# A change to a kernel

A Trainium2 kernel in raw Bass. Each change is traced through the code before it is run; then its result is given, and at the end why.

## The inputs

From the reference program:

~~~python
D_MODEL = 1024
BATCH = 1
SEQ = 256
DEPTH = 1
HEAD_DIM = 64
DILATED_GROUPS = ((128, 1), (512, 4), (2048, 16))
N_DIL = len(DILATED_GROUPS)
HEADS_PER_GROUP = 8
N_ATTN_HEADS = N_DIL * HEADS_PER_GROUP
ATTN_WIDTH = N_ATTN_HEADS * HEAD_DIM
ATTN_OUT_WIDTH = HEADS_PER_GROUP * HEAD_DIM
ATTN_BLOCK = 128
N_REL_BUCKETS = 32
REL_MAX_DISTANCE = 2048
D_INNER = 2 * D_MODEL
SSM_HEAD_DIM = 64
N_SSM_HEADS = D_INNER // SSM_HEAD_DIM
N_SSM_GROUPS = 4
HEADS_PER_SSM_GROUP = N_SSM_HEADS // N_SSM_GROUPS
D_STATE = 128
CONV_WIDTH = 4
SSD_CHUNK = 128
XBC_WIDTH = D_INNER + 2 * N_SSM_GROUPS * D_STATE
N_BRANCHES = 2
D_FF = -(-8 * D_MODEL // (3 * 256)) * 256
IN_PROJ_WIDTH = 3 * ATTN_WIDTH + D_INNER + XBC_WIDTH + N_SSM_HEADS + N_BRANCHES * D_MODEL
EPS = 1e-6
DEPTH_2 = 4
GRID_W = 64
CTX_LEN = 256
N_MIXERS = 3
D_FF_2 = 4 * D_MODEL
GLA_HEADS = 4
GLA_KEY_DIM = D_MODEL // 2
GLA_VAL_DIM = D_MODEL
GLA_DK = GLA_KEY_DIM // GLA_HEADS
GLA_DV = GLA_VAL_DIM // GLA_HEADS
def setup_inputs(seed=0):
    out = dict(first_inputs(seed))
    for name, value in second_inputs(seed + 1).items():
        if name != "x":
            out[name + "_2"] = value
    return out
def setup_inputs(seed=0):
    import zlib
    import numpy as np
    out = dict(_drawn_inputs(seed))
    spreads = {}
    factors = {'norm1_w': 2.782,
     'conv_b': 3.427,
     'ssm_norm_w': 4.72,
     'norm2_w': 3.795,
     'g_norm_mix_2': 5.091,
     'g_norm_mlp_2': 3.401,
     'gla_b_g_2': 4.261,
     'gla_g_head_2': 8.0,
     'conv_b_pw1_2': 43.289,
     'conv_b_dw_2': 37.326,
     'conv_ln_g_2': 43.538,
     'conv_ln_b_2': 178.795,
     'conv_b_pw2_2': 64.0,
     'attn_g_q_2': 28.379,
     'attn_g_k_2': 25.991,
     'd_skip': 2.9}
    for name, (base, spread) in spreads.items():
        noise = np.random.default_rng([zlib.crc32(name.encode()), seed]).standard_normal(out[name].shape)
        drawn = base * np.exp(spread * noise) if base else spread * noise
        out[name] = __import__('jax').numpy.asarray(drawn.astype(out[name].dtype))
    for name, factor in factors.items():
        out[name] = (out[name] * factor).astype(out[name].dtype)
    return out
~~~

## The kernel

This version passes the check below. Parts that the changes do not touch are left out, as marked.

~~~python
from contextlib import ExitStack
import numpy as np
import concourse.bass as bass
from concourse import mybir
F32 = mybir.dt.float32
F32R = mybir.dt.float32r
ALU = mybir.AluOpType
ACT = mybir.ActivationFunctionType
AX = mybir.AxisListType
P = 128
D = 1024
KC = D // P
S = 256
# ... lines 14 to 17 left out
RAW = 4
SPL = 2
MODU = 24
GAPM = 2
# ... lines 22 to 27 left out
HD = 64
GROUP_HEADS = 8
# ... lines 30 to 41 left out
FC = FF // P
XC = XBC // P
LAYERS = 4
FF2 = 4 * D
GH = 4
DV = 256
GCH = 64
TAPS = 31
# ... lines 50 to 53 left out
def layout(items):
    at, n = {}, 0
    for name, w in items:
        at[name] = (n, w)
        n += w
    return at, n
VEC, NVEC = layout([
    ("norm1", KC), ("norm2", KC), ("final", KC), ("conv_w", 4 * XC), ("conv_b", XC), ("dskip", DI // P),
# ... lines 62 to 68 stand in the diff
    c = np.zeros((P, NCST), np.float32)
    def put(name, a):
# ... lines 71 to 105 left out
    half = HD // 2
# ... lines 107 to 117 left out
        self.eng, self.sems, self.n = eng, sems, {}
    def value(self, key):
        return self.n.get(key, 0)
    def next(self, name, k=1, key=None):
        key = key or "w " + name
        self.n[key] = self.n.get(key, 0) + k
        return self.sems[name], self.value(key)
    def made(self, name, k=1):
        self.n["m " + name] = self.n.get("m " + name, 0) + k
        return self.sems[name], k
    def answered(self, made, taken):
        return self.sems[taken], self.value("m " + made)
    def own(self, name):
        return self.sems[name], self.value("m " + name)
# ... lines 132 to 138 stand in the diff
    "turned_taken", "values_ready",
    "y_gated", "gates_used", "dt_abs", "dt_log", "dta_ready", "sums_ready", "xs_turned", "xs_taken", "b_turned", "b_taken",
# ... lines 141 to 147 stand in the diff
def unit_plan():
    u = []
    def run(what, n):
        u.extend((what, k) for k in range(n))
# ... lines 152 to 211 left out
    if what in ("q", "k", "v"):
# ... lines 213 to 222 left out
def mod_first(layer, m):
    return 18 if m >= 18 else 0
def mod_last(layer, m):
    return m in (17, MODU - 1)
G1W = 48
def used(what):
    rows = {"attn_branch": 4, ("ffn_out", 2): FC - 2 * KC}.get(what, KC)
# ... lines 230 to 233 left out
def places(ring):
    split = [p for p, (what, k) in enumerate(ring) if not is_mod(what)]
    plain = [p for p, (what, k) in enumerate(ring) if is_mod(what)]
    at = {}
    for n, p in enumerate(split):
        what, k = ring[p]
# ... lines 240 to 248 left out
    b.vec = sb(ctx, "vec", [P, NVEC])
# ... lines 250 to 254 left out
    b.part = [sb(ctx, f"part{i}", [P, T2]) for i in range(4)]
    b.rstd = sb(ctx, "rstd", [P, T2])
    b.cond = sb(ctx, "cond", [P, KC, 32 + COND])
    b.modrow = sb(ctx, "modrow", [P, UC])
    b.mod = [sb(ctx, f"mod{i}", [P, 2 * MODC]) for i in range(2)]
    b.modg = [sb(ctx, f"modg{i}", [P, 2 * KC * 2]) for i in range(2)]
    b.sg = [sb(ctx, f"sg{i}", [P, T2]) for i in range(2)]
    b.small = sb(ctx, "small", [P, 64])
    with ExitStack() as one:
        b.xn1 = [sb(one, f"xn1{n}", [P, KC, S], F32R) for n in ("hi", "lo")]
# ... lines 265 to 304 left out
        b.go = sb(st, "go", [P, 4, DV])
# ... lines 306 to 324 left out
    b.bank = [ctx.enter_context(nc.psum_tensor(f"bank{i}", [P, 512], F32)) for i in range(8)]
# ... lines 326 to 334 left out
def turns_of_first():
    return sum(len(turned_groups(qt)) for _, qt in PAIRS)
# ... lines 337 to 339 left out
def chunks_of(n):
# ... lines 341 to 346 stand in the diff
    if n < 6:
        return b.sg[n - 4][:].rearrange("p (a t) -> p a t", t=S)
# ... lines 349 to 383 left out
def loads(nc, b, dram, R, sp):
# ... lines 385 to 388 left out
    sp.dma_start(b.vec[:, 0:KC], dram["vec"][:, 0:KC]).then_inc(R.sems["first_loaded"], 16)
    wall, ring = dram["wall"], dram["ring"]
    split, plain, at = places(ring)
# ... lines 392 to 396 left out
                sp.wait_ge(R.sems["mod_rows"], plain.index(before) + 1)
            else:
                sp.wait_ge(R.sems["lo_ready"], split.index(before) + 1)
# ... lines 400 to 404 left out
                sp.wait_ge(R.sems["chunk_taken"], 2 * at[("mlp_in", block[0][1] - 1), 0] + 2)
            if n >= 2:
                sp.wait_ge(R.sems["mod_multiplied"], n - 1)
# ... lines 408 to 410 left out
            sp.dma_start(b.vec[:, KC:NVEC], dram["vec"][:, KC:NVEC]).then_inc(R.sems["params_loaded"], 16)
# ... lines 412 to 422 left out
def products(nc, b, R, pe, ring):
    mm = nc.tensor.matmul
    g = {"chunks": 0, "unit": 0, "norms": 0, "mods": 0}
    split, plain, at = places(ring)
    bank = b.bank
    cst = lambda name: b.cst[:, CST[name][0]:CST[name][0] + CST[name][1]]
    ident, ones, tri = cst("ident"), cst("ones"), cst("tri")
    def three(out, w, x, first, last):
        (wh, wl), (xh, xl) = w, x
        mm(out, wh, xh, start=first, stop=False)
# ... lines 433 to 441 stand in the diff
                pe.wait_ge(*R.next("chunk_taken", both))
            out = bank[2 * s + c]
            if not tokens_out:
# ... lines 445 to 450 stand in the diff
                tiles = t // P // 2
                for a in range(tiles):
                    o = (c * tiles + a) * P
                    for k in range(kc):
                        last = three(out[:, a * UC:(a + 1) * UC], [h[:, k0 + k, o:o + P] for h in x],
                                     [w[s][:, k, :] for w in (b.whi, b.wlo)], k == 0, k == kc - 1)
            last.then_inc(*R.made("chunk_ready", both))
            g["chunks"] += both
            if between and c == 0:
                between()
        g["unit"] += 1
    def first_units(x, tokens, kc=KC, tail=4, single=False):
        columns = [(n, c) for n in range(2) for c in range(1 if single and not n else 2)]
        made = lambda n: 2 if single and not n else 1
# ... lines 465 to 491 left out
            pe.wait_ge(R.sems["chunk_taken"], g["chunks"] - 1)
# ... lines 493 to 501 left out
    def mods(layer, n, bank_of_sums, first):
        for _ in range(n):
            m = g["mods"]
            pos = plain[m]
            assert ring[pos] == (("mod", layer), m - plain_blocks(layer))
            w = b.raw[pos % RAW]
            if m == 0:
                pe.wait_ge(R.sems["cond_ready"], 1)
            place, size, groups = together(m)
            if m > plain_blocks(layer) + first:
                if place == 0:
                    mod_sums(m - 1, layer, bank_of_sums)
            elif m:
                pe.wait_ge(*R.next("mod_taken"))
            pe.wait_ge(R.sems[f"raw_loaded{pos % RAW}"], 16 * (pos // RAW + 1))
            for kk in range(KC):
                strip = 32 * (kk % 4)
                last = mm(bank_of_sums[strip:strip + 32, 0:UC], b.cond[:, kk, COND - 2 * place:COND - 2 * place + 32],
                          w[:, kk, :], start=(place == 0 and kk < 4), stop=(place == size - 1 and kk >= 4))
            last.then_inc(*R.made("mod_rows"))
            g["mods"] += 1
    def mod_sums(m, layer, bank_of_sums):
        place, size, groups = together(m)
        assert place == size - 1
        pe.wait_ge(R.sems["mod_rows_taken"], groups + 1)
        o = UC + 4 * (m - place - plain_blocks(layer))
        out = bank_of_sums[:, o:o + 4 * size].rearrange("p (m c s) -> p m c s", c=2, s=2)
        for c in range(2):
            last = mm(out[:, :, c, :], b.modrow[:, c * P:(c + 1) * P], cst("stripe")[:, 0:2 * size], start=True, stop=True)
        last.then_inc(*R.made("mod_ready"))
    def group_sums(n):
        done = R.value("m group_summed")
        pe.wait_ge(R.sems["mod_multiplied"], VGROUP * (done + 1))
        pe.wait_ge(R.sems["group_rows"], done // VGROUPS)
# ... lines 536 to 540 left out
    def group_turn():
        pe.wait_ge(*R.next("group_rows"))
        pe.wait_ge(*R.next("mod_taken"))
# ... lines 544 to 546 left out
        last.then_inc(*R.made("group_ready"))
    def stage(n, x, t, fresh=False, beside=None, between=None, ahead=0, **kw):
        for k in range(n):
            what, number = ring[split[g["unit"] - max(ahead - k, 0)]]
            if k >= ahead:
                unit(x, t, fresh=fresh and k == 0, between=between and (lambda: between(k)), **kw)
            if beside:
                beside(k)
# ... lines 555 to 562 stand in the diff
                group_sums(m // VSTEP - 1)
            if layer < LAYERS - 1 and m == VSPAN + 1:
                group_turn()
    def keep_on(n, out):
        for _ in range(n):
            mm(out[:, :], ones, cst("restart"), start=True, stop=True)
    def norm_sum(t, n=KC, within=None):
# ... lines 570 to 573 left out
        mm(bank[4][:, 0:t], ones, b.part[2][:, 0:t], start=True, stop=False)
        if within:
# ... lines 576 to 588 stand in the diff
    for gr in range(NG):
        last = mm(bank[(4, 6, 7)[gr]][0:GROUP_HEADS, 0:384], b.relb[:, gr * GROUP_HEADS:(gr + 1) * GROUP_HEADS],
                  b.rel[:, 0:384], start=True, stop=True)
    last.then_inc(*R.made("rel_rows"))
    stage(6, b.xn1, S)
    stage(6, b.xn1, S, tokens_out=True)
    pe.wait_ge(R.sems["chunk_taken"], 2 * at["z"])
    pe.wait_ge(R.sems["mod_taken"], 1)
    def beside(before):
        for k in range(8):
            s = g["unit"] % SPL
            pe.wait_ge(*R.next("lo_ready"))
# ... lines 601 to 614 left out
        for _ in range(n):
# ... lines 616 to 621 left out
        for odd, gr, o, col in PIECES:
# ... lines 623 to 631 left out
    def values(n):
# ... lines 633 to 635 left out
            pe.wait_ge(R.sems["part_ready"], KC + j)
        tiles = [(gr, kt) for gr in range(NG) for kt in range(qt + 1)]
        for i, (gr, kt) in enumerate(tiles):
            for odd in range(2):
                base, col = HD * odd, (gr * GROUP_HEADS + 2 * j + odd) * HD
# ... lines 641 to 683 left out
    stage(4, b.ao, S, kc=4, fresh=True)
    stage(12, b.xn1, S)
    stage(1, b.xn1, S, tokens_out=True)
    pe.wait_ge(R.sems["chunk_taken"], 2 * at["gates"])
# ... lines 688 to 736 left out
        last = mm(bank[6][:, ct * 64 + 32:ct * 64 + 64], ones, b.dt[:, 2, ct, :], start=True, stop=True)
    last.then_inc(*R.made("sums_ready"))
    for gr in range(SSM_G):
        last = nc.tensor.transpose(bank[7][:, gr * P:(gr + 1) * P], b.bc[:, gr, 0:P], ident)
# ... lines 741 to 770 left out
    stage(1, b.big, S, fresh=True)
    group_sum(3)
    stage(3, b.big, S)
    stage(4, b.big, S, k0=KC, fresh=True)
    stage(4, b.big, S, fresh=True)
# ... lines 776 to 778 left out
        stage(n, b.xn1, S, fresh=(p == 0))
        stage(4, b.big, S, kc=n, fresh=True)
# ... lines 781 to 793 left out
    def gla(i, t):
        last_layer = i == LAYERS - 1
        gate_bank, turn_bank, o_bank = bank[4], bank[5], bank[6:8]
# ... lines 797 to 829 left out
        pe.wait_ge(R.sems["chunk_taken"], 2 * at[("gla_qk", i // 3)])
        stage(2, b.xn, asked(i), beside=first_gates, ahead=1)
        stage(2, b.xn, T2)
        stage(4, b.xn, T2, tokens_out=True, beside=first_weights)
        for _ in slow_unit(b.xn, t):
            pass
        pe.wait_ge(R.sems["chunk_taken"], 2 * at[("gla_r", i // 3)])
# ... lines 837 to 891 left out
        pe.wait_ge(R.sems["chunk_taken"], 2 * at[("gla_out", i // 3)])
# ... lines 893 to 902 left out
            pe.wait_ge(R.sems["chunk_taken"], 2 * (at["pw1"] + k + 1))
# ... lines 904 to 925 left out
        stage(8, b.xn, T2, between=join_before, beside=depthwise_before, ahead=2)
# ... lines 927 to 942 left out
        for _ in first_units(b.xn, (T2, T2)):
# ... lines 944 to 1003 left out
                pe.wait_ge(R.sems["part_lo"], parts_before + j - 1)
# ... lines 1005 to 1013 left out
            pe.wait_ge(R.sems["chunk_taken"], 2 * at["att_v"])
# ... lines 1015 to 1017 left out
        stage(2, b.xn, T2, beside=heads_before, ahead=2)
        stage(3, b.xn, T2, beside=lambda k: heads_before(2 + k))
        stage(1, b.xn, T2, tokens_out=True, between=heads_and_scores)
# ... lines 1021 to 1031 left out
                pe.wait_ge(R.sems["chunk_taken"], 2 * at["att_out"])
# ... lines 1033 to 1040 left out
        stage(4, b.xn, T2, fresh=True)
# ... lines 1042 to 1074 left out
def splits_and_functions(nc, b, R, act, ring):
    fn = nc.scalar.activation
    g = {"unit": 0, "taken": 0, "part": 0}
    blocks, plain, at = places(ring)
    bank = b.bank
    def tables():
        nc.scalar.preload_act_table_set("natural_log_exp_and_others")
    def split():
        u = g["unit"]
        pos = blocks[u]
        act.wait_ge(R.sems[f"raw_loaded{pos % RAW}"], 16 * (pos // RAW + 1))
        if u >= SPL:
            act.wait_ge(*R.next("chunk_ready", 2, "hl_free"))
        rows, cols = used(ring[pos][0])
        nc.scalar.copy(b.whi[u % SPL][:, rows, cols], b.raw[pos % RAW][:, rows, cols]).then_inc(*R.made("hi_ready"))
        g["unit"] += 1
    def split_half(half):
        u = g["unit"]
        pos = blocks[u]
# ... lines 1094 to 1100 stand in the diff
    def part(dst, src=None, width=None, by_chunk=None):
        if by_chunk is None:
            act.wait_ge(*R.next("part_ready"))
        else:
            act.wait_ge(R.sems["chunk_taken"], by_chunk)
        src = b.part[g["part"] % 4][:, 0:width] if src is None else src
        nc.scalar.copy(dst, src).then_inc(*R.made("part_hi"))
        g["part"] += 1
    def chunk():
        act.wait_ge(*R.next("chunk_ready", 1, "evac"))
    def room():
        act.wait_ge(R.sems["chunk_taken"], R.value("evac") + (-2))
    def stage(n, body=None, last=False, ahead=False, skip=-1, made=0):
        for k in range(n):
            if not (last and k == n - 1) and not (ahead and k == (1 if n > 1 else -1)) and k != skip and k >= made:
                split()
            if body is None:
                R.n["evac"] = R.n.get("evac", 0) + 2
            else:
                body(k)
            g["taken"] += 1
# ... lines 1122 to 1127 left out
    def taken_squares(t, half=True, tabled=False):
# ... lines 1129 to 1135 left out
                act.wait_ge(R.sems["chunk_taken"], R.value("evac"))
                square(2 * k + c, b.x[:, 2 * k + c, 0:t], t)
        return body
    def rstd(t, width, ahead=True):
# ... lines 1140 to 1143 left out
    def rstd_of(t, width):
        act.wait_ge(*R.next("sum_ready"))
        fn(b.rstd[:, 0:t], bank[4][:, 0:t], ACT.Ln, bias=b.small[:, 63:64], scale=1.0 / width) \
            .then_inc(*R.made("stat_read"))
        act.wait_ge(*R.own("stat_read"))
        fn(b.rstd[:, 0:t], b.rstd[:, 0:t], ACT.Exp, scale=-0.5).then_inc(*R.made("rstd_ready"))
# ... lines 1150 to 1163 stand in the diff
    fn(b.small[:, 0:16], b.vec[:, cv:cv + 16], ACT.Sigmoid).then_inc(*R.made("gate_ready"))
    stage(18)
    def z_column(c):
        chunk()
        nc.scalar.copy(b.z[:, 2 * (g["taken"] - at["z"]) + c, :], bank[2 + c][:, 0:S]).then_inc(*R.made("fill_taken"))
    def copy_normaliser():
        act.wait_ge(*R.next("norm_ready"))
        nc.scalar.copy(b.sg[0][:, 0:S], bank[5][:, S:T2]).then_inc(*R.made("norm_copied"))
    tables()
    for n, (j, qt) in enumerate(PAIRS):
# ... lines 1174 to 1176 left out
        for odd in range(2):
            col = 2 * (n % 2) + odd
# ... lines 1179 to 1221 left out
    fn(ab, ab, ACT.Exp, scale=-1.0).then_inc(*R.made("act_step"))
    act.wait_ge(*R.own("act_step"))
    fn(ab, ab, ACT.Ln, bias=1.0).then_inc(*R.made("dt_log"))
# ... lines 1225 to 1251 left out
        fn(r, r, ACT.Exp, scale=-0.5).then_inc(*R.made("rstd_ready"))
# ... lines 1253 to 1302 left out
    stage(8, branches, made=2)
    for c in range(6, KC):
        part(b.big[0][:, c, :], width=S)
    stage(4, taken_squares(S, half=False))
    tables()
    rstd(S, D, ahead=False)
# ... lines 1309 to 1317 left out
        fn(dst, src, ACT.Ln, bias=bias, scale=1.0 / D).then_inc(*R.made(taken))
        act.wait_ge(*R.own(taken))
        return fn(dst, dst, ACT.Exp, scale=-0.5)
# ... lines 1321 to 1326 left out
            act.wait_ge(R.sems["chunk_taken"], R.value("evac"))
# ... lines 1328 to 1375 left out
    def gla(i, t):
        last_layer = i == LAYERS - 1
# ... lines 1378 to 1385 left out
        def decays(h, d):
# ... lines 1387 to 1391 left out
            fn(z, z, ACT.Exp, scale=1.0 / 16).then_inc(*R.made("kd_exp"))
        def turned(h, d):
            act.wait_ge(*R.next("kdt_ready"))
            nc.scalar.copy(turned_keys(b, h, d), bank[5][:].rearrange("p (a t) -> p a t", t=P)) \
                .then_inc(*R.made("kdt_taken"))
        def output_norm(h, half):
            act.wait_ge(*R.next("o_ready"))
            at = 4 * h + 2 * half
            for tt in range(2):
                fn(b.modrow[:], bank[6 + half][:, tt * DV:(tt + 1) * DV], ACT.Square,
                   accum_out=b.small[:, at + tt:at + tt + 1]).then_inc(*R.made("act_step"))
                act.wait_ge(*R.own("act_step"))
            fn(b.small[:, 16 + at:18 + at], b.small[:, at:at + 2], ACT.Ln, bias=b.small[:, 63:64], scale=1.0 / DV) \
# ... lines 1405 to 1411 stand in the diff
        def gated_parts(c, n, waits):
            for fc in range(c, c + n):
                act.wait_ge(*R.next("ot_taken", waits if fc == c else 1))
                nc.scalar.copy(b.xn[0][:, fc, 0:t], b.silu[:, fc, 0:t]).then_inc(*R.made("part_hi"))
# ... lines 1416 to 1426 left out
        stage(1, ahead=True)
        stage(4, beside_qk, skip=0)
# ... lines 1429 to 1433 left out
        for h in range(GH):
            ahead = h + 1 < GH
            tables()
            if h:
                output_norm(h - 1, 0)
# ... lines 1439 to 1447 stand in the diff
            if ahead:
                log_gate(h + 1, 1)
                decays(h + 1, 1)
# ... lines 1451 to 1457 stand in the diff
        output_norm(GH - 1, 0)
        gated_parts(6, 2, 1 if last_layer else 3)
        stage(4, taken_squares(t, half=not last_layer), ahead=True)
    def conv():
        def glu(k):
# ... lines 1463 to 1468 left out
            fn(b.sg[0][:], bank_of(1)[:], ACT.Sigmoid, bias=b.vec[:, bg:bg + 1]).then_inc(*R.made("gate_ready"))
# ... lines 1470 to 1479 left out
        stage(8, glu, ahead=True)
# ... lines 1481 to 1486 left out
        act.wait_ge(R.sems["part_lo"], R.value("m part_hi"))
# ... lines 1488 to 1497 left out
                act.wait_ge(R.sems["part_lo"], R.value("m part_hi") + (-3))
# ... lines 1499 to 1504 left out
        stage(4, taken_squares(T2, tabled=True), ahead=True)
    def attention():
# ... lines 1507 to 1520 left out
                act.wait_ge(R.sems["chunk_taken"], R.value("evac"))
                fn(b.part[n][:], b.aqk[:, c, :], ACT.Square).then_inc(*R.made("head_squares"))
        def exponent(n):
# ... lines 1524 to 1528 left out
            for odd in range(2):
                col = 2 * (n % 2) + odd
# ... lines 1531 to 1536 left out
        stage(2, head_squares, ahead=True)
# ... lines 1538 to 1561 left out
        rstd(t, D, ahead=paired(i, 1))
# ... lines 1563 to 1574 left out
def halves_and_mixes(nc, b, R, pool, ring, dram):
    tt = nc.gpsimd.tensor_tensor
    g = {"part": 0}
    split, plain, at = places(ring)
    def part(hi, lo, src=None, width=None):
# ... lines 1580 to 1583 left out
    def sum_squares(t, n=KC):
        total = b.part[2][:, 0:t]
        for c in range(1, n - 1):
            pool.wait_ge(*R.next("square_ready", 2 if c == 1 else 1))
# ... lines 1588 to 1591 left out
        R.next("square_ready")
    def parts_elsewhere(n):
        R.next("part_hi", n)
        g["part"] += n
# ... lines 1596 to 1602 stand in the diff
    pool.dma_start(tab, b.reltab[:]).then_inc(R.sems["rel_stored"], 16)
# ... lines 1604 to 1640 left out
            pool.wait_ge(R.sems["chunk_taken"], 2 * at[("gla_g1", i // 3)])
# ... lines 1642 to 1645 left out
            pool.wait_ge(R.sems["part_lo"], g["part"])
# ... lines 1647 to 1661 left out
            pool.wait_ge(R.sems["chunk_taken"], 2 * at["att_k"] + 2)
# ... lines 1663 to 1672 left out
def vectors(nc, b, R, dve, ring):
    ttn, sct, stt, cp = nc.vector.tensor_tensor, nc.vector.tensor_scalar, nc.vector.scalar_tensor_tensor, \
        nc.vector.tensor_copy
    g = {"unit": 0, "taken": 0, "part": 0, "rows": 0}
    blocks, plain, at = places(ring)
    bank = b.bank
    def vec(name, c=0, w=1):
        o = VEC[name][0]
        if isinstance(c, int):
            return b.vec[:, o + c:o + c + w]
        return b.vec[:, bass.ds(c + o, w)]
# ... lines 1684 to 1689 left out
    def step(ins):
        ins.then_inc(*R.made("dve_step"))
        dve.wait_ge(*R.own("dve_step"))
    def split():
        u = g["unit"]
        dve.wait_ge(*R.next("hi_ready"))
        rows, cols = used(ring[blocks[u]][0])
# ... lines 1697 to 1703 stand in the diff
        ins = ttn(b.wlo[u % SPL][:, rows, :], b.raw[blocks[u] % RAW][:, rows, :], b.whi[u % SPL][:, rows, :],
# ... lines 1705 to 1710 stand in the diff
            dve.wait_ge(*R.next("part_lo"))
        g["part"] += 1
        return b.part[(g["part"] - 1) % 4][:, 0:width]
    def in_place():
        R.n["w part_lo"] += 1
        g["part"] += 1
    def chunk():
        dve.wait_ge(*R.next("chunk_ready"))
    def bank_of(c):
        return bank[2 * (g["taken"] % SPL) + c]
    def stage(n, body, last=False, ahead=False, made=0):
        for k in range(n):
            if not (last and k == n - 1) and not (ahead and k == 0) and k >= made:
                split()
            what, number = ring[blocks[g["taken"]]]
            body(k)
            g["taken"] += 1
            beside = mod_beside(what, number)
            if beside:
# ... lines 1730 to 1738 stand in the diff
        if m:
            dve.wait_ge(R.sems["mod_ready"], m)
        cp(b.modrow[:], bank_of_rows[:, 0:UC]).then_inc(*R.made("mod_rows_taken"))
        g["rows"] += 1
    def take_mods(layer, k, n, sums):
        dve.wait_ge(R.sems["mod_ready"], together(plain_blocks(layer) + k + n - 1)[2] + 1)
        put_mods(layer, k, n, sums[:, UC + 4 * k:UC + 4 * (k + n)])
    def put_mods(layer, k, n, sums):
        m = b.mod[layer % 2][:].rearrange("p (m s) -> p m s", s=2)
        ttn(m[:, 2 * k:2 * (k + n), :], sums.rearrange("p (m s) -> p m s", s=2),
            vec("b_mod", layer * MODC + 2 * k, 2 * n).unsqueeze(2).to_broadcast([P, 2 * n, 2]), ALU.add) \
            .then_inc(*R.made("mod_taken"))
# ... lines 1751 to 1758 left out
    def multiply(layer, m):
        m -= VFIRST
        for op in range(8 * VMOD * m // VSPAN, 8 * VMOD * (m + 1) // VSPAN) if 0 <= m < VSPAN else ():
            n = R.value("m mod_multiplied")
            block, kc, s = op // 8, op % 8 // 2, op % 2
# ... lines 1764 to 1768 left out
                    dve.wait_ge(R.sems["group_summed"], n // VGROUP - 1)
# ... lines 1770 to 1773 left out
            if block % 2 == 0 and kc == 0:
                ins = sct(acc, w, c, None, ALU.mult)
            else:
                ins = stt(acc, w, c, acc, ALU.mult, ALU.add)
# ... lines 1778 to 1784 left out
    def take_to(buf, t, off=0, reverse=False, scale=None):
        def body(k):
            for c in range(2):
# ... lines 1788 to 1792 left out
                if scale is None:
                    cp(dst, src).then_inc(*R.made("chunk_taken"))
                else:
                    sct(dst, src, scale, None, ALU.mult).then_inc(*R.made("chunk_taken"))
        return body
# ... lines 1798 to 1805 stand in the diff
            else:
                stt(dst[:, c, 0:S], b.x[:, c, 0:S], vec(name, c), b.rstd[:, 0:S], ALU.mult, ALU.mult) \
                    .then_inc(*R.made("norm_input"))
    step(nc.vector.memset(b.small[:], EPS))
# ... lines 1810 to 1815 stand in the diff
    dve.wait_ge(*R.next("gate_ready"))
    ttn(b.cond[:, :, COND:COND + 2], vec("c", 0, 16).rearrange("p (k s) -> p k s", s=2),
        b.small[:, 0:16].rearrange("p (k s) -> p k s", s=2), ALU.mult).then_inc(*R.made("cond_ready"))
# ... lines 1819 to 1831 left out
    def front(n):
        j, qt = PAIRS[n]
        nk, o, col = P * (qt + 1), P - P * qt, 2 * (n % 2)
# ... lines 1835 to 1851 left out
    def pair(c):
# ... lines 1853 to 1858 left out
    for n, (j, qt) in enumerate(PAIRS):
        col = 2 * (n % 2)
# ... lines 1861 to 1886 left out
    def conv4(k):
        for tap in range(3):
            for c in range(2):
# ... lines 1890 to 1897 left out
                ins = stt(b.cacc[n][:], b.cin[n][:, tap:tap + S], vec("conv_w", ch * 4 + tap), b.cacc[n][:],
# ... lines 1899 to 2088 left out
    def norm_mod(i, which, t):
# ... lines 2090 to 2107 left out
        for c in range(KC):
            p = part(t)
            for s, o in streams(t):
                sc = 2 * (which * KC + c) + s
                scale = scales[:, c:c + 1] if i == 0 and which == 0 and s == 0 else b.modg[i % 2][:, sc:sc + 1]
                last = stt(p[:, o:o + S], b.x[:, c, o:o + S], scale, b.rstd[:, o:o + S], ALU.mult, ALU.mult)
                if c == 0 and s == 0 and t > S:
                    last.then_inc(*R.made("stream_ready"))
            last.then_inc(*R.made("part_ready"))
            if c == 0:
                second_half(0)
# ... lines 2119 to 2133 stand in the diff
                chunk()
                for s, o in streams(t):
                    ch = 2 * k + c
                    last = stt(b.x[:, ch, o:o + S], bank_of(c)[:, o:o + S], mcol(i, v, ch, s),
# ... lines 2138 to 2142 left out
    def gla(i, t):
        last_layer = i == LAYERS - 1
        gi = i // 3
# ... lines 2146 to 2175 left out
        def take_weights(h, d):
            dve.wait_ge(*R.next("att_ready"))
            tiles = asked(i) // P
            ttn(b.att[h % 2][d][:, 0:tiles, :], bank[4][:, 0:tiles * GCH].rearrange("p (a t) -> p a t", t=GCH),
                cst("causal" if d == 0 else "anticausal").unsqueeze(1).to_broadcast([P, tiles, GCH]), ALU.mult) \
                .then_inc(*R.made("att_taken"))
        def update(h, s, d):
            n = [[4, 5, 6, 7, 0, 1, 2, 3], [7, 6, 5, 4, 3, 2, 1, 0]][d][s]
            dve.wait_ge(*R.next("s_ready"))
            new, old = b.gs2[d][(s + 1) % 2], b.gs2[d][s % 2]
            if s == 0:
                cp(new, bank[d][:, 0:DV]).then_inc(*R.made("s_taken"))
            else:
# ... lines 2189 to 2207 stand in the diff
            chunk()
            dve.wait_ge(*R.next("gate_ready"))
# ... lines 2210 to 2212 left out
        def qk(k):
            for c in range(2):
                chunk()
                ch = 2 * k + c
                scale, t = ((D // 2 // GH) ** -0.5, asked(i)) if k < 2 else (1.0, T2)
                sct(b.gqk[:, ch, 0:t], bank_of(c)[:, 0:t], scale, None, ALU.mult).then_inc(*R.made("chunk_taken"))
# ... lines 2219 to 2239 left out
        for h in range(GH):
            ahead = h + 1 < GH
            for s in range(8):
                if s < 7:
                    for d in range(2):
                        update(h, s, d)
# ... lines 2246 to 2253 stand in the diff
                    if ahead:
                        sum_gates(h + 1, 0)
                elif s == 2:
# ... lines 2257 to 2259 left out
                        decay(h + 1, 0)
                elif s == 3:
# ... lines 2262 to 2272 stand in the diff
                    elif not last_layer:
                        gate_output(h, 0, S, S, bank[5])
                elif s == 6:
                    if ahead:
                        decay(h + 1, 1)
                    elif not last_layer:
                        gate_output(h, 1, S, S, bank[4])
# ... lines 2280 to 2290 stand in the diff
    def conv(i):
        for c in range(KC):
            for o in (0, PADT + S):
                nc.vector.memset(b.u[:, c, :, o:o + PADT], 0.0).then_inc(*R.made("dve_step"))
        dve.wait_ge(*R.own("dve_step"))
# ... lines 2296 to 2304 left out
        def taps(k):
            dve.wait_ge(*R.next("dw_based"))
            acc = b.dw[:, k, :].rearrange("p (s t) -> p s t", s=2)
            for tap in range(4 * TAP_GROUPS[k], TAPS):
                ins = stt(acc, b.u[:, k, :, tap:tap + S], vec("dw_w", k * TAPS + tap), acc, ALU.mult, ALU.add)
# ... lines 2310 to 2350 left out
    def attention(i):
# ... lines 2352 to 2375 left out
        def maxima(n):
            nk = T2 if PAIR_STEPS[n][1] < 2 else S
            dve.wait_ge(*R.next("scores_ready", 2))
            col = 2 * (n % 2)
# ... lines 2380 to 2395 left out
        def pair(j):
# ... lines 2397 to 2447 left out
def program(nc, x, vec, cst, rel, relb, wall, wg2, rope, out):
# ... lines 2449 to 2452 left out
    with ExitStack() as ctx:
# ... lines 2454 to 2457 left out
        def _(sp):
            loads(nc, b, dram, Role(nc.sync, sems), sp)
        @block.tensor
        def _(pe):
            products(nc, b, Role(nc.tensor, sems), pe, ring)
        @block.scalar
        def _(act):
            splits_and_functions(nc, b, Role(nc.scalar, sems), act, ring)
        @block.gpsimd
        def _(pool):
            halves_and_mixes(nc, b, Role(nc.gpsimd, sems), pool, ring, dram)
        @block.vector
        def _(dve):
            vectors(nc, b, Role(nc.vector, sems), dve, ring)
def lay_out(a):
    def feat(v):
        return np.ascontiguousarray(v.reshape(-1, P).T)
    def rows(v):
        return np.broadcast_to(v.reshape(1, -1), (P, v.size))
# ... lines 2477 to 2479 left out
    cols = {
        "norm1": feat(a["norm1_w"]), "norm2": feat(a["norm2_w"]), "final": feat(a["final_norm_w"]),
        "conv_w": taps(a["conv_w"][0]), "conv_b": feat(a["conv_b"]),
        "dskip": feat(np.repeat(a["d_skip"][0], HD)), "ssm_norm": feat(a["ssm_norm_w"]),
        "b_mod": feat(a["b_mod_2"]), "g_mix": feat(a["g_norm_mix_2"]), "g_mlp": feat(a["g_norm_mlp_2"]),
        "gla_b": feat(a["gla_b_g_2"]), "pw1_b": feat(a["conv_b_pw1_2"]), "dw_w": taps(a["conv_w_dw_2"][0]),
        "dw_b": feat(a["conv_b_dw_2"]), "ln_g": feat(a["conv_ln_g_2"]), "ln_b": feat(a["conv_ln_b_2"]),
# ... lines 2487 to 2493 stand in the diff
        r, c = w.shape
        u = np.zeros((P, KC, UC), np.float32)
        u[:, :r // P, :c] = w.reshape(r // P, P, c).transpose(1, 0, 2)
        return u.reshape(P, UW)
# ... lines 2498 to 2594 left out
~~~

## The check

Each version is built for the chip and then run in the instruction-level simulator with its race detector on. The run must end, and the outputs must be finite and agree with the reference within bounds. A version can fail by a data race, a semaphore race, a deadlock, NaN or inf, wrong values, a read of memory that it has not written, or a refusal by the build. The simulator fills memory that was never written with NaN and refuses most reads of bytes that still belong to an earlier tile.

## Change 1, to the kernel above

~~~diff
--- before.py
+++ after.py
@@ -62,7 +62,7 @@
     ("ssm_norm", DI // P), ("b_mod", LAYERS * MODC), ("g_mix", LAYERS * KC), ("g_mlp", LAYERS * KC),
     ("gla_b", 2 * 2 * GH), ("pw1_b", 2 * KC), ("dw_w", KC * TAPS), ("dw_b", KC), ("ln_g", KC), ("ln_b", KC),
     ("pw2_b", KC), ("g_q", 1), ("g_k", 1), ("c", 2 * KC), ("dt_b", SSM_HEADS), ("a_log", SSM_HEADS),
-    ("g_head", 2 * DV)])
+    ("g_head", 2 * DV // P)])
 CST, NCST = layout([("ident", P), ("ones", P), ("tri", P), ("blocks", P), ("causal", GCH), ("anticausal", GCH),
                     ("restart", T2), ("stripe", 32), ("heads", 4 * VGROUPS), ("one_row", 31 + VGROUPS)])
 def constants():
@@ -132,7 +132,7 @@
 SEMS = (["raw_loaded%d" % i for i in range(RAW)] + [
     "ctx_square", "ctx_summed", "ctx_sum_ready", "final_square", "weighted_square", "both_summed", "final_inverse", "first_loaded", "params_loaded", "tables_loaded", "x_loaded", "ctx_loaded", "first_summed", "rel_table", "rel_stored", "rel_loaded0", "rel_loaded1", "wg2_loaded",
     "rope_loaded", "keys_swapped", "result_ready", "stored",
-    "cond_ready", "mod_ready", "mod_taken", "mod_rows", "mod_rows_taken", "vmod_loaded0", "vmod_loaded1", "mod_multiplied", "group_summed", "group_rows", "group_ready", "half_ready", "stream_ready", "stream_hi", "hi_ready", "lo_ready", "chunk_ready", "chunk_taken", "part_ready", "part_hi", "part_lo",
+    "cond_ready", "mod_ready", "mod_taken", "mod_rows", "mod_rows_taken", "vmod_loaded0", "vmod_loaded1", "mod_multiplied", "group_summed", "group_rows", "group_ready", "half_ready", "own_square", "low_half", "stream_ready", "stream_hi", "hi_ready", "lo_ready", "chunk_ready", "chunk_taken", "part_ready", "part_hi", "part_lo",
     "dve_step", "act_step", "norm_input", "square_ready", "square_summed", "sum_ready", "stat_read", "rstd_ready",
     "gate_ready", "rel_rows", "cin_ready", "conv_ready", "xbc_ready",
     "scores_ready", "piece_ready", "fill_taken", "z_sig", "z_gated", "logits_taken", "neg_max", "exp_ready", "recip_ready", "probs_ready", "turned_ready",
@@ -141,7 +141,7 @@
     "toend_in", "toend_exp", "toend_ready", "state_ready", "state_taken", "cb_ready", "cb_taken",
     "spread_ready", "gap_ready", "decay_ready", "spread_exp", "mix_ready", "y_ready", "y_taken",
     "zg_ready", "z_ready", "zlog_ready", "cum_ready", "expb_ready", "gaps_ready", "kd_exp", "kd_ready",
-    "kdt_ready", "kdt_taken", "att_ready", "att_taken", "s_ready", "s_taken", "o_ready", "o_taken", "osq_ready",
+    "kdt_ready", "kdt_taken", "att_ready", "att_taken", "s_ready", "s_taken", "o_ready", "o_taken",
     "ot_ready", "ot_taken", "tapw_ready", "strips_ready", "strips_taken", "strips_joined",
     "dw_based", "dw_ready", "mean_summed", "mean_ready", "mean_taken", "centred", "ln_ready",
     "norm_ready", "norm_copied", "head_squares", "heads_summed", "qstat_read", "qn_ready", "rot_ready", "rot_taken"])
@@ -341,6 +341,8 @@
     return [j for j in range(2 * KC) if parts_by(n - 1) < 4 * (j + 1) <= parts_by(n)]
 def square_of(b, c):
     return b.part[(0, 1, 3)[c % 3]][:]
+def half_of(pair, n):
+    return pair[n // 2][:, (n % 2) * S:(n % 2 + 1) * S]
 def gates_of(b, n):
     if n < 4:
         return b.x[:, 2 * n:2 * n + 2, S:T2]
@@ -433,9 +435,12 @@
         mm(out, wh, xl, start=False, stop=False)
         return mm(out, wl, xh, start=False, stop=last)
     def unit(x, t, kc=KC, k0=0, tokens_out=False, fresh=False, single=False,
-             between=None):
+             between=None, halves=False):
         s = g["unit"] % SPL
-        pe.wait_ge(*R.next("lo_ready"))
+        if halves:
+            pe.wait_ge(R.sems["low_half"], 1)
+        else:
+            pe.wait_ge(*R.next("lo_ready"))
         for c in range(1 if single else 2):
             both = 2 if single else 1
             if g["chunks"] >= 4:
@@ -445,6 +450,8 @@
                 for k in range(kc):
                     if fresh and c == 0:
                         pe.wait_ge(*R.next("part_lo"))
+                    if halves and c == 0 and k == kc // 2:
+                        pe.wait_ge(*R.next("lo_ready"))
                     last = three(out[:, 0:t], [w[s][:, k, c * P:(c + 1) * P] for w in (b.whi, b.wlo)],
                                  [h[:, k0 + k, 0:t] for h in x], k == 0, k == kc - 1)
             else:
@@ -555,8 +562,10 @@
             mod = mod_beside(what, number)
             if mod:
                 mods(mod[0], 1, bank[5], mod_first(*mod))
-                if mod_last(*mod):
+                if mod_last(*mod) and what != "xbc":
                     mod_sums(plain_blocks(mod[0]) + mod[1], mod[0], bank[5])
+            if (what, number) == ("xbc", 6):
+                mod_sums(MODU - 1, 0, bank[5])
             layer, m = mlp_unit(what, number)
             m -= VFIRST
             if layer < LAYERS - 1 and m >= VSTEP and m % VSTEP == 0:
@@ -576,13 +585,23 @@
             within()
         pe.wait_ge(*R.next("square_ready", n))
         mm(bank[4][:, 0:t], ones, b.part[(n - 1) % 2][:, 0:t], start=False, stop=True).then_inc(*R.made("sum_ready"))
+    pe.wait_ge(R.sems["dve_step"], 2)
+    zeros = b.cond[:].rearrange("p k s -> p (k s)")
+    for _ in range(8):
+        mm(bank[7][:, 0:S], zeros[:, 0:P], zeros[:, 0:S], start=True, stop=True)
     pe.wait_ge(R.sems["first_loaded"], 32)
-    for c in range(KC):
+    for c in range(KC // 2):
         pe.wait_ge(*R.next("square_ready"))
-        mm(bank[4][:, 0:S], ones, b.part[c % 4][:, 0:S], start=(c == 0), stop=(c == KC - 1)) \
-            .then_inc(*R.made("first_summed" if c < KC - 1 else "sum_ready"))
+        mm(bank[4][:, 0:S], ones, b.part[c][:, 0:S], start=(c == 0), stop=False)
+        pe.wait_ge(R.sems["own_square"], c + 1)
+        last = mm(bank[4][:, 0:S], ones, half_of(b.sg, c), start=False, stop=(c == KC // 2 - 1))
+    last.then_inc(*R.made("sum_ready"))
     g["norms"] += 1
-    stage(6, b.xn1, S, fresh=True)
+    for _ in range(9):
+        mm(bank[7][:, 0:S], zeros[:, 0:P], zeros[:, 0:S], start=True, stop=True)
+    unit(b.xn1, S, fresh=True, halves=True)
+    mods(0, 1, bank[5], mod_first(0, 0))
+    stage(5, b.xn1, S)
     pe.wait_ge(R.sems["params_loaded"], 48)
     pe.wait_ge(R.sems["tables_loaded"], 32)
     pe.wait_ge(R.sems["stat_read"], 1)
@@ -1094,7 +1113,8 @@
         rows = slice(half * KC // 2, (half + 1) * KC // 2)
         if half == 0:
             act.wait_ge(R.sems[f"raw_loaded{pos % RAW}"], 16 * (pos // RAW + 1))
-            act.wait_ge(*R.next("chunk_ready", 2, "hl_free"))
+            if u >= SPL:
+                act.wait_ge(*R.next("chunk_ready", 2, "hl_free"))
         nc.scalar.copy(b.whi[u % SPL][:, rows, :], b.raw[pos % RAW][:, rows, :]) \
             .then_inc(*R.made("hi_ready" if half else "half_ready"))
         g["unit"] += half
@@ -1150,14 +1170,13 @@
     tables()
     act.wait_ge(R.sems["dve_step"], 2)
     act.wait_ge(R.sems["x_loaded"], 16)
+    for c in range(KC // 2):
+        fn(b.part[c][:, 0:S], b.x[:, c, 0:S], ACT.Square).then_inc(*R.made("square_ready"))
+    rstd_of(S, D)
+    split_half(0)
     for c in range(KC):
-        if c >= 4:
-            act.wait_ge(*R.next("first_summed"))
-        fn(b.part[c % 4][:, 0:S], b.x[:, c, 0:S], ACT.Square).then_inc(*R.made("square_ready"))
-    R.next("first_summed", 3)
-    rstd_of(S, D)
-    split()
-    for c in range(KC):
+        if c == 2:
+            split_half(1)
         part(b.xn1[0][:, c, :], width=S)
     act.wait_ge(R.sems["params_loaded"], 48)
     cv = VEC["c"][0]
@@ -1405,7 +1424,12 @@
                 .then_inc(*R.made("act_step"))
             act.wait_ge(*R.own("act_step"))
             fn(b.small[:, 32 + at:34 + at], b.small[:, 16 + at:18 + at], ACT.Exp, scale=-0.5) \
-                .then_inc(*R.made("osq_ready"))
+                .then_inc(*R.made("act_step"))
+            act.wait_ge(*R.own("act_step"))
+            for tt in range(2):
+                last = fn(b.go[:, 2 * half + tt, :], bank[6 + half][:, tt * DV:(tt + 1) * DV], ACT.Identity,
+                          scale=b.small[:, 32 + at + tt:33 + at + tt])
+            last.then_inc(*R.made("o_taken"))
         def output_gate(k, c):
             chunk()
             fn(b.silu[:, 2 * k + c, 0:t], bank[2 + c][:, 0:t], ACT.Sigmoid).then_inc(*R.made("gate_ready"))
@@ -1439,9 +1463,12 @@
             if ahead:
                 log_gate(h + 1, 0)
                 decays(h + 1, 0)
+                split_half(0)
+                split_half(1)
                 turned(h + 1, 0)
             else:
-                split()
+                split_half(0)
+                split_half(1)
                 gated_parts(0, 4, 1)
             if not last_layer:
                 output_norm(h, 1)
@@ -1451,7 +1478,6 @@
                 output_gate(h + 1, 0)
                 turned(h + 1, 1)
                 output_gate(h + 1, 1)
-                split()
                 g["taken"] += 1
             else:
                 gated_parts(4, 2, 1)
@@ -1596,7 +1622,7 @@
     def parts(n, pair, t):
         for c in range(n):
             part(pair[0][:, c, 0:t], pair[1][:, c, 0:t], width=t)
-    R.next("square_ready", KC)
+    R.next("square_ready", KC // 2)
     parts(KC, b.xn1, S)
     pool.wait_ge(R.sems["rel_table"], 1)
     tab = dram["reltab"]
@@ -1697,7 +1723,7 @@
         ttn(b.wlo[u % SPL][:, rows, cols], b.raw[blocks[u] % RAW][:, rows, cols], b.whi[u % SPL][:, rows, cols],
             ALU.subtract).then_inc(*R.made("lo_ready"))
         g["unit"] += 1
-    def split_half(half):
+    def split_half(half, told=None):
         u = g["unit"]
         rows = slice(half * KC // 2, (half + 1) * KC // 2)
         dve.wait_ge(*R.next("hi_ready" if half else "half_ready"))
@@ -1705,6 +1731,8 @@
                   ALU.subtract)
         if half:
             ins.then_inc(*R.made("lo_ready"))
+        elif told:
+            ins.then_inc(*R.made(told))
         g["unit"] += half
     def part(width):
         if g["part"] >= 4:
@@ -1730,9 +1758,11 @@
                 place, size, groups = together(plain_blocks(beside[0]) + beside[1])
                 if place == size - 1:
                     take_rows(bank[5])
-                if mod_last(*beside):
+                if mod_last(*beside) and what != "xbc":
                     m = mod_first(*beside)
                     take_mods(beside[0], m, beside[1] + 1 - m, bank[5])
+            if (what, number) == ("xbc", 6):
+                take_mods(0, mod_first(0, MODU - 1), MODU - mod_first(0, MODU - 1), bank[5])
     def take_rows(bank_of_rows):
         m = g["rows"]
         dve.wait_ge(R.sems["mod_rows"], GROUP_ENDS[m])
@@ -1798,8 +1828,8 @@
     def norm1(name, dst=None):
         dve.wait_ge(*R.next("rstd_ready"))
         for c in range(KC):
-            if name == "norm1" and c == 4:
-                split()
+            if name == "norm1" and c in (2, 4):
+                split_half(c // 4, "low_half")
             if dst is None:
                 stt(part(S), b.x[:, c, 0:S], vec(name, c), b.rstd[:, 0:S], ALU.mult, ALU.mult) \
                     .then_inc(*R.made("part_ready"))
@@ -1810,6 +1840,9 @@
     step(nc.vector.memset(b.small[:, 61:62], EPS * EPS))
     step(nc.vector.memset(b.cond[:], 0.0))
     dve.wait_ge(R.sems["x_loaded"], 16)
+    for c in range(KC // 2):
+        chunk_of_x = b.x[:, KC // 2 + c, 0:S]
+        ttn(half_of(b.sg, c), chunk_of_x, chunk_of_x, ALU.mult).then_inc(*R.made("own_square"))
     dve.wait_ge(R.sems["first_loaded"], 32)
     norm1("norm1")
     dve.wait_ge(R.sems["params_loaded"], 48)
@@ -2119,15 +2152,15 @@
             elif c > 1:
                 second_half(c - 1)
         second_half(KC - 1)
+        if ahead:
+            take_rows(bank[5])
+            take_mods(i + 1, which * GAPM, GAPM, bank[5])
         if i == 0 and which == 0:
             dve.wait_ge(R.sems["final_inverse"], 1)
             for c in range(KC):
                 stt(b.x[:, c, 0:S], b.x[:, c, 0:S], vec("final", c), b.sg[0][:, 0:S], ALU.mult, ALU.mult) \
                     .then_inc(*R.made("norm_input"))
             dve.wait_ge(*R.own("norm_input"))
-        if ahead:
-            take_rows(bank[5])
-            take_mods(i + 1, which * GAPM, GAPM, bank[5])
     def add_gated(i, v, t, beside=None):
         def body(k):
             for c in range(2):
@@ -2189,19 +2222,12 @@
                 dve.wait_ge(R.sems["s_taken"], R.n["m s_taken"] - 1)
                 stt(new, old, b.ends[h % 2][d][:, n:n + 1], bank[d][:, 0:DV], ALU.mult, ALU.add) \
                     .then_inc(*R.made("s_taken"))
-        gh = VEC["g_head"][0] + gi * DV
-        def scale_output(h, half):
-            dve.wait_ge(*R.next("osq_ready"))
-            for tt in (2 * half, 2 * half + 1):
-                col = 32 + 4 * h + tt
-                last = stt(b.go[:, tt, :], bank[6 + half][:, (tt % 2) * DV:(tt % 2 + 1) * DV],
-                           b.small[:, col:col + 1], b.vec[:, gh:gh + DV], ALU.mult, ALU.mult)
-            last.then_inc(*R.made("o_taken"))
         def gate_output(h, c, o, n, turn_bank):
             dve.wait_ge(*R.next("ot_ready"))
             dve.wait_ge(*R.own("chunk_taken"))
             r = b.silu[:, 2 * h + c, o:o + n]
-            ttn(r, turn_bank[:, o:o + n], r, ALU.mult).then_inc(*R.made("ot_taken"))
+            stt(r, turn_bank[:, o:o + n], vec("g_head", gi * DV // P + c), r, ALU.mult, ALU.mult) \
+                .then_inc(*R.made("ot_taken"))
             if o == 0:
                 in_place()
         def take_gate(k, c):
@@ -2246,8 +2272,6 @@
                 if s == 0:
                     if ahead:
                         log_gate(h + 1, 0)
-                    if h:
-                        scale_output(h - 1, 0)
                 elif s == 1:
                     if h:
                         gate_output(h - 1, 0, 0, t, bank[5])
@@ -2262,11 +2286,11 @@
                     if ahead:
                         take_weights(h + 1, 0)
                     take_gate(h, 1)
+                    split_half(0)
                 elif s == 4:
                     if ahead:
                         log_gate(h + 1, 1)
-                    if not last_layer:
-                        scale_output(h, 1)
+                    split_half(1)
                 elif s == 5:
                     if ahead:
                         sum_gates(h + 1, 1)
@@ -2280,11 +2304,7 @@
                 elif ahead:
                     take_gate(h + 1, 0)
                     take_weights(h + 1, 1)
-                    split()
                     g["taken"] += 1
-                else:
-                    split()
-        scale_output(GH - 1, 0)
         for c in range(2):
             gate_output(GH - 1, c, 0, S, bank[5 - c])
         stage(4, add_gated(i, 2, t), ahead=True)
@@ -2487,7 +2507,7 @@
         "pw2_b": feat(a["conv_b_pw2_2"]), "g_q": np.tile(a["attn_g_q_2"][0], 2)[:, None],
         "g_k": np.tile(a["attn_g_k_2"][0], 2)[:, None],
         "c": np.stack([feat(a["c_2"]), feat(a["c_ctx_2"])], axis=2).reshape(P, -1),
-        "dt_b": rows(a["dt_bias"]), "a_log": rows(a["a_log"]), "g_head": rows(a["gla_g_head_2"]),
+        "dt_b": rows(a["dt_bias"]), "a_log": rows(a["a_log"]), "g_head": feat(a["gla_g_head_2"]),
     }
     vec = np.concatenate([cols[n] for n in VEC], axis=1)
     def unit(w):
~~~

### Trace

1. The diff in order.
- `g_head` shrinks from 2*DV = 512 columns to 2*DV//P = 4. Its filler changes from `rows` to `feat`.
- Semaphores `own_square` and `low_half` are added, and `osq_ready` is removed.
- `half_of` gives S-wide halves of the two `b.sg` tiles.
- PE `unit` gains `halves`: it waits `low_half` first and `lo_ready` at k == 4.
- The last mod sums of `xbc` move to `("xbc", 6)` on PE, with a matching DVE take. Bank 5 is involved.
- The PE start gains `dve_step` >= 2, 8 matmuls on `b.cond` into bank 7, a square-sum loop in bank 4 of four trips with two matmuls each, 9 more matmuls, and one unrolled unit.
- ACT: `split_half` waits `chunk_ready` only for u >= SPL, there are four squares instead of eight, and the first split is halved.
- ACT `output_norm` scales banks 6/7 into `b.go` and raises `o_taken`. GLA splits are halved.
- Pool skips 4 `square_ready` instead of 8.
- DVE: `split_half` gains `told`, norm1 splits at c = 2 and 4, and squares of chunks 4..7 go to `b.sg`. `take_rows` moves, `scale_output` goes, and `gate_output` multiplies by `g_head`.

2. `g_head`. `feat` of 512 values reshapes to (4, 128).T, so shape [128, 4], equal to the layout width 2*256//128 = 4. `vec("g_head", gi * DV // P + c)` gives columns 0,1 for gi = 0 and 2,3 for gi = 1. After the turn, partition is the feature inside chunk c, so a [P, 1] scalar is the right form. `stt` has one PSUM tensor, one SBUF tensor and one pointer scalar, which is legal. This closes.

3. Start of PE: who writes `b.cond` before the new matmuls? PE waits `pe.wait_ge(R.sems["dve_step"], 2)` and then does `mm(bank[7][:, 0:S], zeros[:, 0:P], zeros[:, 0:S], ...)`, where `zeros` is all of `b.cond`, flattened. The buffer is [P, 8, 32 + COND], at least 256 columns, so the bounds hold.
DVE writes it in these lines, in order:
`step(nc.vector.memset(b.small[:], EPS))` raises `dve_step` to 1, then DVE waits 1.
`step(nc.vector.memset(b.small[:, 61:62], EPS * EPS))` raises it to 2, then DVE waits 2.
`step(nc.vector.memset(b.cond[:], 0.0))` raises it to 3, then DVE waits 3.
`step` uses `made("dve_step")` with k = 1, so each counts once.

4. Question: does any other wait on PE cover the third step? Before the first eight matmuls the only wait in the hunk is value 2. That value is reached when the column-61 memset finishes, which is exactly when DVE is released to issue the memset of `b.cond`. PE and DVE are released by the same event. PE then reads `b.cond` partitions 0..127, columns 0..255, while DVE writes the same bytes. The Trainium skill's architecture page says the engines run their own streams and only semaphores order them. ACT waits for 2 as well, but ACT needs only `b.small`, written by steps 1 and 2, so for it 2 is the proper count. For PE the count needed is 3. Nothing orders the read with the write.

5. Could a left-out line put an earlier increment on `dve_step` after `cond` or write `b.cond` first? The step lines are consecutive: 1809, then 1810 and 1811 in the hunk. An extra increment before them would make value 2 come even earlier. An earlier write of `b.cond` would not order the memset against the matmuls either. The overlap stands.

6. The nine later matmuls come after `own_square` 1..4. DVE raises those after `step(memset(b.cond))` has waited for 3, so these reads are ordered. Only the first eight are exposed.

7. Square sum. ACT writes `b.part[0..3]` and raises `square_ready` 1..4; DVE writes `sg[0]` halves and `sg[1]` halves, with `own_square` 1..4. PE takes c = 0..3: `start` only at c = 0, and the last half-sum has `stop` at c = 3. It is eight addends in bank 4, then `sum_ready` 1. Pool's skip of KC // 2 matches four increments. DVE overwrites part 0 only after `rstd_ready`, which follows the sum. Closes.

8. First split. ACT raises `half_ready` 1 before part 0. DVE at c = 2 waits 1, subtracts rows 0..3 and raises `low_half` to 1. ACT after parts 0 and 1 raises `hi_ready` 1; DVE at c = 4 waits it and raises `lo_ready` 1. ACT's part 1 needs `part_ready` 2, made before c = 2 on DVE. No cycle. PE starts k = 0 after `low_half` 1 and takes `lo_ready` 1 at k = 4. The `part_lo` takes number eight, as before.

9. GLA output. ACT's square and Exp steps are each followed by a wait on `own("act_step")`, so the scale in `b.small` has landed before the Identity read. `o_taken` comes once per half, as the removed DVE line gave it, and on the second tile, after in-order ACT work. ACT reads PSUM and writes SBUF, which is legal. The PE-side wait lines for `b.go` are left out.
The split on ACT and DVE is half 0 then half 1 once per head, total GH, the same as the removed `split()` calls. DVE at s = 3 needs `half_ready`, raised by ACT after `decays`; the remaining PE lines are left out.

10. xbc sums. PE and DVE both move to unit ("xbc", 6), the same condition on each side, with `take_mods` waiting `mod_ready` for the group. The `take_rows` move only brings it ahead of the final norm. Nothing printed breaks these.

11. Weighing. The accounting of steps 7 to 10 balances where it is printed. The fault is at the very start and does not depend on timing: the first eight matmuls read `b.cond` on a semaphore value one short of its memset. A read that catches NaN fill would be the same fault seen otherwise, but the products land in bank 7 and are later overwritten by the `rel_rows` matmuls with `start=True`. The forecast is that the race detector reports the PE read of `b.cond` against the DVE memset.

Verdict before the run: it fails with a data race (chance of passing: 4 in 100).

### Result

The version failed with a data race.

~~~text
RaceCondition: Single-core race (core 0)
READ(cond) without proper synchronization with prior op WRITE(cond) which is DVE instruction #3, but this READ is only synchronized with DVE instructions through #2.
Prior Instruction I-22970 : DVE Memset wait:S[dve_step]>=2 out=[dt.float32@cond_set:[[336, 128], [1, 336]]] mode=Const constant=0  update:S[dve_step]++1
Current Instruction I-819 :  PE Matmult wait:S[dve_step]>=2 out=[dt.float32@bank7_set:[[512, 128], [1, 256]]] in=[dt.float32@cond_set:[[336, 128], [1, 256]], dt.float32@cond_set:[[336, 128], [1, 128]]] start_tensor_calc=True stop_tensor_calc=True tile_size=(128, 128) tile_position=(0, 0) 
~~~

## Trying a fix

Step 4 found it: I-819, a PE matmul reading `cond`, waits `dve_step` >= 2; I-22970, DVE instruction #3, makes count 3. PE needs 3. Step 6 missed the reverse hazard: nothing orders the nine later reads before DVE's `COND` column write. Reading constant `ones` removes it without another semaphore.

~~~diff
--- before.py
+++ after.py
@@ -586,5 +586,5 @@
         pe.wait_ge(*R.next("square_ready", n))
         mm(bank[4][:, 0:t], ones, b.part[(n - 1) % 2][:, 0:t], start=False, stop=True).then_inc(*R.made("sum_ready"))
-    pe.wait_ge(R.sems["dve_step"], 2)
+    pe.wait_ge(R.sems["dve_step"], 3)
     zeros = b.cond[:].rearrange("p k s -> p (k s)")
     for _ in range(8):
@@ -598,6 +598,6 @@
     last.then_inc(*R.made("sum_ready"))
     g["norms"] += 1
-    for _ in range(9):
-        mm(bank[7][:, 0:S], zeros[:, 0:P], zeros[:, 0:S], start=True, stop=True)
+    for _ in range(18):
+        mm(bank[7][:, 0:P], ones, ones, start=True, stop=True)
     unit(b.xn1, S, fresh=True, halves=True)
     mods(0, 1, bank[5], mod_first(0, 0))
~~~

Count 3 orders the memset before the first eight reads; `sum_ready`, then `rstd_ready`, puts those before DVE's later `cond` write. Eighteen products of 128 columns replace nine of 256, from `ones`, which the square sum already reads. Their bank 7 values are finite and likely overwritten before any read. No counts are added. The main remaining risk is a second fault among left-out GLA lines: the earlier half splits or `b.go` now written by ACT. Chance of passing: 77 in 100.

The patched version passed the check.

The run confirms 3 as the count for the first eight reads; the patched version was not run on a chip. That hunk cures the reported race. The swap to `ones` was not tested alone, so the try's "nothing orders the nine later reads" is likely, not shown: the `params_loaded` issue stands partly in left-out lines. The swap gives up zero operands but keeps 18 products of 128 columns for nine of 256.

## Why change 1 failed

The deciding rule comes from the code: each `step` raises `dve_step` by one and waits for it, so a count shows only the memsets up to it, and the value that ends one memset releases the next. Before the change the printed opening of PE did not read `b.cond`; the first reader there was `mods`, behind `cond_ready`.

The later warm-up has its own rule: a write needs an order after earlier reads too. Its nine reads follow the matmul that raises `sum_ready`, and DVE's write of `b.cond[:, :, COND:COND + 2]` reaches back only to that matmul through the printed chain of `gate_ready`, the part copies and `rstd_ready`. A second race is likely there; no run showed it.

On a chip the engines are ordered only by semaphores, per the Trainium skill's architecture page, so the overlap is real. No printed line consumes these bank 7 products, so harm to an output is not settled.

The trace in hindsight. Steps 3 and 4 decided it. Step 6 is likely false in "Only the first eight are exposed": the nine later reads are ordered after the memset, but no printed line orders them before DVE's later write of `b.cond[:, :, COND:COND + 2]`. For `b.cond` the trace checked only read after write. Step 11 is false in "later overwritten by the `rel_rows` matmuls": those write `[0:GROUP_HEADS, 0:384]`, so 8 of 128 partitions. Step 9 leaned partly on left-out PE lines.

To carry over. When one engine reads a buffer that another engine writes, count the increments up to the write that the read needs, and also find what holds the buffer's next writer back until the last read is done.
